# A change to a kernel

A Trainium2 kernel in Tile for eight cores. Each change is traced through the code before it is run; then its result is given, and at the end why.

## The inputs

From the reference program:

~~~python
D_MODEL = 1024
BATCH = 1
SEQ = 1024
DEPTH = 1
D_ATTN = D_MODEL // 2
HEAD_DIM_A = 64
N_HEADS_A = D_ATTN // HEAD_DIM_A
DILATED_BRANCHES = ((128, 1), (512, 4), (2048, 16))
BAND_BLOCK = 128
D_MLSTM = D_MODEL // 2
N_HEADS_M = 4
HEAD_DIM_M = D_MLSTM // N_HEADS_M
CONV_WIDTH = 4
MLSTM_CHUNK = 128
D_MIX = D_ATTN + D_MLSTM
PROJ_WIDTHS = (D_ATTN, D_ATTN, D_ATTN, D_MLSTM, D_MLSTM, D_MLSTM, N_HEADS_M, N_HEADS_M)
N_EXPERTS = 32
TOP_K = 4
D_EXPERT = D_MODEL
SWIGLU_LIMIT = 7.0
SWIGLU_ALPHA = 1.702
MOE_BLOCK = 128
DEEPNORM_ALPHA = (2 * DEPTH) ** 0.25
DEEPNORM_BETA = (8 * DEPTH) ** -0.25
LN_EPS = 1e-5
RMS_EPS = 1e-6
kernel_name = "hymba_dilated_mlstm_moe_deepnorm"
~~~

The reference program's inputs, by name, type and shape, before any split over the cores:

~~~text
x: bfloat16 [1, 1024, 1024]
w_in: bfloat16 [1, 1024, 3080]
conv_w: bfloat16 [1, 4, 512]
conv_b: bfloat16 [1, 512]
w_mq: bfloat16 [1, 4, 128, 128]
w_mk: bfloat16 [1, 4, 128, 128]
b_igate: bfloat16 [1, 4]
b_fgate: bfloat16 [1, 4]
mnorm_g: bfloat16 [1, 512]
w_out: bfloat16 [1, 1024, 1024]
ln1_g: bfloat16 [1, 1024]
ln1_b: bfloat16 [1, 1024]
w_router: bfloat16 [1, 1024, 32]
b_router: bfloat16 [1, 32]
w_gate: bfloat16 [1, 32, 1024, 1024]
b_gate: bfloat16 [1, 32, 1024]
w_up: bfloat16 [1, 32, 1024, 1024]
b_up: bfloat16 [1, 32, 1024]
w_down: bfloat16 [1, 32, 1024, 1024]
b_down: bfloat16 [1, 32, 1024]
ln2_g: bfloat16 [1, 1024]
ln2_b: bfloat16 [1, 1024]
~~~

## The kernel

This version passes the check below. Parts that the changes do not touch are left out, as marked.

~~~python
import numpy as np
import concourse.bass as bass
from concourse import mybir
from concourse.replica_groups import PhysicalAddress, get_dma_mask_from_physical, logical_to_physical_core_id
BF = mybir.dt.bfloat16
F32 = mybir.dt.float32
U32 = mybir.dt.uint32
I32 = mybir.dt.int32
CAP = 256
SYNC = mybir.DependencyInfo(mybir.DependencyClass.Sync, mybir.DependencyReason.SCHED_ONLY)
ALU = mybir.AluOpType
ACT = mybir.ActivationFunctionType
AX = mybir.AxisListType
# ... lines 14 to 67 left out
def kernel(tc, ins, outs):
# ... lines 69 to 76 left out
    x = ins["x"]
    w_in = ins["w_in"]
# ... lines 79 to 83 left out
    with tc.sbuf_pool(name="wpool", bufs=4) as wpool, tc.sbuf_pool(name="keep", bufs=1) as keep, tc.sbuf_pool(name="b16", bufs=2) as b16p:
        psc = tc.psum_pool(name="ps", bufs=6)
        psp = psc.__enter__()
        poc = tc.psum_pool(name="po", bufs=2)
        pop = poc.__enter__()
# ... lines 89 to 94 left out
        idb = idt[:]
# ... lines 96 to 115 left out
        blk128 = cf[:, 516:524]
# ... lines 117 to 127 left out
        V = keep.tile([128, 8, 4, 5], BF, name="V")
# ... lines 129 to 131 left out
        mx_ = mix.__enter__()
        b2c = tc.sbuf_pool(name="b2", bufs=16)
        b2p = b2c.__enter__()
        f4c = tc.sbuf_pool(name="f4", bufs=2)
        f4p = f4c.__enter__()
        ptp = tc.sbuf_pool(name="ptp", bufs=3)
        ptpool = ptp.__enter__()
        s2c = tc.sbuf_pool(name="s2", bufs=4)
        s2p = s2c.__enter__()
# ... lines 141 to 148 left out
        def keep_busy(n, src):
            for i in range(n):
                nc.tensor.matmul(spin[:], src[:, 0:128], src[:, 0:512], start=True, stop=True, skip_group_check=True)
# ... lines 152 to 155 left out
        xs = b16p.tile([128, 8, 1024], BF, name="xs", tag="b16")
        xT = b16p.tile([128, 8, 1024], BF, name="xT", tag="b16")
# ... lines 158 to 171 left out
        for o, nm, k in ((0, "b_gate", 32), (32, "b_up", 32), (64, "b_down", 32), (96, "mnorm_g", 4), (100, "ln1_g", 8), (108, "ln1_b", 8),
                         (116, "conv_w", 4), (120, "conv_b", 1)):
            src = ins[nm][0]
# ... lines 175 to 178 left out
        nc.scalar.dma_start(out=big[:, 0:1], in_=ins["b_igate"][0].partition_broadcast(128), allow_slow_non_contiguous=True)
        nc.scalar.dma_start(out=big[:, 1:2], in_=ins["b_fgate"][0].partition_broadcast(128), allow_slow_non_contiguous=True)
# ... lines 181 to 185 left out
        nc.sync.dma_start(out=wmqk[:, 0, :], in_=ins["w_mq"][0, 0])
        nc.sync.dma_start(out=wmqk[:, 1, :], in_=ins["w_mk"][0, 0])
# ... lines 188 to 191 left out
        nc.sync.dma_start(out=wr[:], in_=ins["w_router"][0].rearrange("(k p) c -> p k c", p=128))
        nc.sync.dma_start(out=brt[:], in_=ins["b_router"][0].partition_broadcast(128))
        nc.sync.dma_start(out=xo[:], in_=x[0, bass.ds(pid * 128, 128), :])
        def xpose(t):
            p = ps(BF, [128, 8, 128])
            for d in range(8):
                nc.tensor.transpose(p[:, d, :], xs[:, t, 128 * d:128 * d + 128], idb)
# ... lines 199 to 211 left out
        nc.tensor.transpose(pcol[:], rows[:], idb)
# ... lines 213 to 231 left out
        def score(o, q, k, mask, first):
            nc.tensor.matmul(o, idb, mask, start=first, stop=False, skip_group_check=True)
            nc.tensor.matmul(o, q, k, start=False, stop=True, skip_group_check=True)
        def p1_local(g):
# ... lines 236 to 243 left out
            if g == 0:
                nc.vector.reduce_max(mxs[:, 0:1], p[:, 0, 128:256], axis=AX.X)
                nc.vector.reduce_max(mxs[:, 1:2], p[:, 1, :], axis=AX.X)
            else:
                nc.vector.reduce_max(mxs[:, 2 * g:2 * g + 2], p[:], axis=AX.X)
        def p1_four():
# ... lines 250 to 252 left out
            nc.vector.reduce_max(mxs[:, 8:12], p[:], axis=AX.X)
        def p1_four2(g):
# ... lines 255 to 258 left out
            nc.vector.reduce_max(mxs[:, 12 + 2 * g:14 + 2 * g], p[:], axis=AX.X)
        def p1_eight(g):
# ... lines 261 to 264 left out
            nc.vector.reduce_max(mxs[:, 16 + 4 * g:20 + 4 * g], p[:], axis=AX.X)
        keep_busy(3, xs[:, 3])
        qkproj(0)
        mm_ = tc.manual_schedule(engines={mybir.EngineType.PE, mybir.EngineType.DVE, mybir.EngineType.Activation})
        mm_.__enter__()
# ... lines 270 to 275 left out
        mm_.__exit__(None, None, None)
        for w in range(4):
            nc.vector.tensor_scalar(dg[:, w, :], idb, cols[:, 116 + w:117 + w], None, ALU.mult)
        wo = b16p.tile([128, 8, 1024], BF, name="wo", tag="b16")
        nc.sync.dma_start(out=wo[0:64], in_=ins["w_out"][0, 0:512, :].rearrange("(s p) c -> p s c", p=64))
        nc.sync.dma_start(out=wo[64:128], in_=ins["w_out"][0, 512:1024, :].rearrange("(s p) c -> p s c", p=64))
        for tl, nm in ((g1, "ln1_g"), (b1, "ln1_b"), (g2, "ln2_g"), (b2, "ln2_b")):
            nc.sync.dma_start(out=tl[:], in_=ins[nm][0].partition_broadcast(128))
        wts = {}
        def load_w(i, pool, halves=(0, 1)):
            e, nm = i // 3, ("w_gate", "w_up", "w_down")[i % 3]
            if (e, nm) not in wts:
                wts[e, nm] = pool.tile([128, 8, 1024], BF, name="wt", tag="b16" if pool is b16p else "wt")
            return [nc.sync.dma_start(out=wts[e, nm][:, 4 * hf:4 * hf + 4, :],
                                      in_=ins[nm][0, e, 512 * hf:512 * hf + 512, :].rearrange("(k p) c -> p k c", p=128)) for hf in halves]
        for i in range(4):
            load_w(i, wpool)
# ... lines 293 to 302 left out
        nc.vector.tensor_tensor(sel, idb[0:48, 0:16], idb[0:48, 16:32], ALU.add)
        nc.vector.tensor_tensor(sel, sel, idb[0:48, 32:48], ALU.add)
# ... lines 305 to 310 left out
        def gates_lf(pg):
# ... lines 312 to 316 left out
            nc.vector.scalar_tensor_tensor(lf, gf, 0.0, t1, ALU.min, ALU.subtract)
            nc.vector.memset(lfp[:, 0:1], 0.0)
            nc.vector.tensor_tensor_scan(lfp[:, 1:8], lf[:, 0:7], zer[:].to_broadcast([128, 7]), 0.0, ALU.add, ALU.add)
        def gates_sum():
            pG = ps(F32, [128, 8])
            nc.tensor.matmul(pG[:], tri_f, lf, start=True, stop=False, skip_group_check=True)
            nc.tensor.matmul(pG[:], ones_f, lfp, start=False, stop=True, skip_group_check=True)
            nc.vector.tensor_copy(G, pG[:])
            nc.vector.tensor_tensor(bj, gi, G, ALU.subtract)
            r1 = gs[:, 2:4, :].rearrange("p a b -> p (a b)")
            nc.vector.tensor_copy(T3[:, 0:16], GB[:])
            nc.vector.tensor_tensor(r1, GB[:], T3[:, 0:16], ALU.subtract)
            nc.vector.tensor_copy(T3[:, 16:32], r1)
            nc.vector.tensor_tensor(T3[:, 32:48], r1, T3[:, 16:32], ALU.subtract)
        def gates_rows():
            p = ps()
            nc.tensor.matmul(p[0:48, 0:128], T3, idb, start=True, stop=True)
# ... lines 334 to 341 left out
        def conv(h):
            hs = slice(512 * h, 512 * h + 512)
# ... lines 344 to 350 left out
            nc.vector.scalar_tensor_tensor(xcT[:, hs], pc[:], cols[:, 120:121], sg[:], ALU.add, ALU.mult)
# ... lines 352 to 359 left out
        def vtok_a():
            p1 = ps(BF, [128, 8, 128])
            for t in range(8):
                nc.tensor.transpose(p1[:, t, :], vT[:, 128 * t:128 * t + 128], idb)
            nc.scalar.copy(va[:, 0, :, 0:64], p1[:, :, 0:64])
            return p1
        def vtok_b():
            p2 = ps(BF, [128, 2, 8, 64])
            for r in range(4):
                for b in range(2):
                    nc.tensor.transpose(p2[:, 0, 2 * r + b, :], vT[0:64, bass.ds(r + 512 * b, 128, step=4)], idb[0:64, 0:64])
            for b in range(8):
                nc.tensor.transpose(p2[:, 1, b, :], vT[0:64, bass.ds(b, 128, step=8)], idb[0:64, 0:64])
# ... lines 373 to 380 left out
        def bc_pe(h):
            bcs[h] = ps(F32, [128, 4, 128]), ps(F32, [128, 4, 128])
            for k, pp in enumerate(bcs[h]):
                for c in range(4):
                    o = 8 * k + 4 * h + c
                    nc.tensor.matmul(pp[:, c, :], sel[:, o:o + 1].to_broadcast([48, 128]), T3T, start=c == 0, stop=c == 3, skip_group_check=True)
        def bc_dve(h):
            pbb, pGb = bcs[h]
            carry = Bb[:, 3, 127:128] if h else zer[:]
            nc.vector.tensor_tensor_scan(Bb[:, 4 * h:4 * h + 4, :].rearrange("p c t -> p (c t)"), pbb[:].rearrange("p c t -> p (c t)"),
                                         carry.to_broadcast([128, 512]), 0.0, ALU.max, ALU.max)
            nc.vector.scalar_tensor_tensor(negm[:, 4 * h:4 * h + 4, :], pGb[0:64], -1.0, Bb[0:64, 4 * h:4 * h + 4, :], ALU.mult, ALU.subtract)
        def bpost():
            nc.vector.tensor_copy(Bend[:], Bb[:, :, 127])
            nc.vector.tensor_tensor(wcol_[:], bj[:], Bend[:], ALU.subtract)
            nc.vector.tensor_tensor(dcol[:, 1:8], Bend[:, 0:7], Bend[:, 1:8], ALU.subtract)
        def bpost2(hh):
            for h in (hh,):
                Xh = s2p.tile([128, 4, 128], F32, name="X", tag="s2")
                Rh = s2p.tile([128, 4, 128], F32, name="R", tag="s2")
                for c in range(4):
                    nc.vector.scalar_tensor_tensor(Xh[:, c, :], mTf, bj[:, 4 * h + c:4 * h + c + 1], Bb[:, 4 * h + c, :], ALU.add, ALU.subtract)
                c0 = 1 if h == 0 else 0
                nc.gpsimd.tensor_tensor(Rh[:, c0:4, :], Bend[:, 4 * h + c0 - 1:4 * h + 3].unsqueeze(2).to_broadcast([128, 4 - c0, 128]), Bb[:, 4 * h + c0:4 * h + 4, :], ALU.subtract)
# ... lines 405 to 410 left out
        def rowmax():
            pmx = ps(F32, [128, 2, 8])
            for r in range(4):
                for b in range(2):
                    nc.tensor.matmul(pmx[:, 0, 4 * b:4 * b + 4], perm2[:, r, :], rh2[:, 4 * b + r, :], start=r == 0 and b == 0, stop=r == 3, skip_group_check=True)
            for b in range(8):
                nc.tensor.matmul(pmx[:, 1, :], perm3[:, b, :], rh3[:, b, :], start=False, stop=b == 7, skip_group_check=True)
            nc.vector.tensor_tensor(mt[:], mxs[:, 0:8], pmx[:, 0, :], ALU.max)
            nc.vector.tensor_tensor(mtb[:], mt[:], pmx[:, 1, :], ALU.max)
        def maxrow(h):
            p = ps()
            for b in range(4):
                nc.tensor.matmul(p[0:1, 128 * b:128 * b + 128], mtb[:, 4 * h + b:4 * h + b + 1], idb, start=b == 0, stop=b == 3, skip_group_check=True)
# ... lines 424 to 428 left out
        def pv(h, o, vt, pt):
            nc.tensor.matmul(o, vt, pt, start=opened[h], stop=False, skip_group_check=True)
# ... lines 431 to 457 left out
        def S(g):
            cur, tot = groups[g]
            p = ps()
            for (kk, qq, mm, vt, outsl, n), off in cur:
                score(p[:, off:off + n], kk, qq, mm, off == 0)
# ... lines 463 to 465 left out
        def PV(g):
            cur, pt = groups[g]
            for (kk, qq, mm, vt, outsl, n), off in cur:
# ... lines 469 to 477 left out
        def qkm(h):
            hs = slice(512 * h, 512 * h + 512)
            p = ps()
            nc.tensor.matmul(p[:], wmqk[:, 0, :], xcT[:, hs], start=True, stop=True)
            nc.scalar.mul(qm[:, hs], p[:], 128.0 ** -0.5)
            p = ps()
            nc.tensor.matmul(p[:], wmqk[:, 1, :], xcT[:, hs], start=True, stop=True)
            nc.vector.tensor_copy(km[:, hs], p[:])
            p = ps(F32, [128, 4, 128])
            for c in range(4):
                nc.tensor.matmul(p[:, c, :], xcT[:, 512 * h + 128 * c:512 * h + 128 * c + 128], wmqk[:, 1, :], start=c == 0, stop=True, skip_group_check=True)
# ... lines 489 to 510 left out
        def weights():
            nc.scalar.activation(wcol_[:], wcol_[:], ACT.Exp)
            nc.scalar.activation(dcol[:, 1:8], dcol[:, 1:8], ACT.Exp)
            nc.gpsimd.tensor_tensor(vw[:], vm[:], wcol_[:].unsqueeze(2).to_broadcast([128, 8, 128]), ALU.mult)
# ... lines 515 to 522 left out
        def state(h):
            p = ps(F32, [128, 4, 128])
            for c in range(4 * h, min(7, 4 * h + 4)):
                nc.tensor.matmul(p[:, c % 4, :], kt[:, c, :], vw[:, c, :], start=c % 4 == 0, stop=True, skip_group_check=True)
# ... lines 527 to 536 left out
        def intra(h):
            p = ps(F32, [128, 4, 128])
            for c in range(4 * h, 4 * h + 4):
                nc.tensor.matmul(p[:, c % 4, :], km[:, 128 * c:128 * c + 128], qm[:, 128 * c:128 * c + 128], start=c % 4 == 0, stop=True, skip_group_check=True)
# ... lines 541 to 545 left out
        def router_pool():
            nc.gpsimd.tensor_tensor(gwr, wr[:], g1c.unsqueeze(2).to_broadcast([128, 8, 32]), ALU.mult)
            nc.gpsimd.tensor_tensor(gb_wr[:, :, 32:64], wr[:], b1c.unsqueeze(2).to_broadcast([128, 8, 32]), ALU.mult)
# ... lines 549 to 555 left out
        def hm_num(h):
            p = ps(F32, [128, 4, 128])
            for c in range(4 * h, 4 * h + 4):
                nc.tensor.matmul(p[:, c % 4, :], vm[:, c, :], PT[:, c, :], start=c % 4 == 0, stop=c == 0, skip_group_check=True)
                if c:
                    nc.tensor.matmul(p[:, c % 4, :], Cb[:, c, :], qs[:, c, :], start=False, stop=True, skip_group_check=True)
# ... lines 562 to 570 left out
        def la_out(h):
            hs = slice(512 * h, 512 * h + 512)
# ... lines 573 to 575 left out
            nc.vector.tensor_tensor(snd[0:64, hs], po[h][0:64, :], la[:], ALU.mult)
        assert len(groups) == 9, len(groups)
        mm_ = tc.manual_schedule(engines={mybir.EngineType.PE, mybir.EngineType.DVE, mybir.EngineType.Activation, mybir.EngineType.Pool})
        mm_.__enter__()
# ... lines 580 to 584 left out
        nc.vector.tensor_tensor(rh2[:], mxs[:, 8:16].unsqueeze(2).to_broadcast([128, 8, 4]), own2.unsqueeze(1).to_broadcast([128, 8, 4]), ALU.mult)
        p1_eight(0)
        p1_eight(1)
        nc.vector.tensor_tensor(rh3[:], mxs[:, 16:24].unsqueeze(2).to_broadcast([128, 8, 8]), own3.unsqueeze(1).to_broadcast([128, 8, 8]), ALU.mult)
# ... lines 589 to 599 left out
        S(0)
        S(1)
# ... lines 602 to 619 left out
        S(2)
# ... lines 621 to 623 left out
        S(3)
# ... lines 625 to 629 left out
        S(4)
# ... lines 631 to 635 left out
        S(5)
        PV(3)
        PV(4)
        h0 = hm_num(0)
        S(6)
        PV(5)
        hm_div(0, *h0)
        S(7)
        h1 = hm_num(1)
        PV(6)
        S(8)
        router_pe()
        PV(7)
        la_out(0)
        hm_div(1, *h1)
        PV(8)
        la_out(1)
        mm_.__exit__(None, None, None)
        dump("snd", snd[:])
        warm = ps()
        def busy(n, src):
            for i in range(n):
                nc.tensor.matmul(warm[:], idb, src, start=True, stop=True, skip_group_check=True)
        mm_ = tc.manual_schedule(engines={mybir.EngineType.PE})
        mm_.__enter__()
        busy(7, zt[:, 0:512])
        busy(4, snd[:, 0:512])
        rcv = b2t([128, 8, 128], "rcv")
        with tc.collective(replica_groups=GROUPS, shared_outs=[rcv[:]], sems=1) as cc:
            inc = cc.remote_dma_broadcast_einops(rcv[:], snd[:].rearrange("p (s t) -> p s t", s=8), remote_sem=cc.sems[0],
                                                 rearrange="R p S t -> S p R t")
            cc.wait_inc(cc.sems[0], inc, acquire=[rcv[:]])
        epsr = mx_.tile([128, 1], F32, name="epsr")
        nc.vector.memset(epsr[:], 1e-6)
        mm_.__exit__(None, None, None)
        mm_ = tc.manual_schedule(engines={mybir.EngineType.PE, mybir.EngineType.DVE, mybir.EngineType.Activation})
        mm_.__enter__()
        sq = b2t([128, 8, 128], "sq")
        rs = b2t([128, 4, 128], "rs")
        rsl = s2p.tile([128, 4, 128], F32, name="rsl", tag="s2")
        rc2 = b2t([128, 8, 128], "rc2")
        hm = b2t([128, 8, 128], "hm")
        nc.gpsimd.tensor_copy(rc2[0:64], rcv[0:64])
        psss = [ps(F32, [128, 2, 128]) for _ in range(2)]
        S4_ = [slice(0, 4), slice(4, 8)]
        sqis = [nc.vector.tensor_tensor(sq[64:128, S4_[g]], rcv[64:128, S4_[g]], rcv[64:128, S4_[g]], ALU.mult) for g in range(2)]
# ... lines 682 to 688 stand in the diff
                for i in range(2):
                    nc.tensor.matmul(psss[g][:, h, :], ones_o[64:128, :], sq[64:128, 4 * g + 2 * h + i, :], start=(h == 0 and i == 0), stop=i == 1, skip_group_check=True)
        busy(5, rcv[:, 0:4, :])
        for g in range(2):
            nc.vector.tensor_tensor(hm[64:128, S4_[g]], rcv[64:128, S4_[g]], gm[64:128, S4_[g]], ALU.mult)
        for g in range(2):
            nc.scalar.activation(rsl[64:128, 2 * g:2 * g + 2], psss[g][64:128], ACT.Ln, bias=epsr[64:128])
            nc.scalar.activation(rs[64:128, 2 * g:2 * g + 2], rsl[64:128, 2 * g:2 * g + 2], ACT.Exp, scale=-0.5)
            nc.vector.tensor_tensor(rc2[64:128, S4_[g]].rearrange("p (h i) t -> p h i t", i=2), hm[64:128, S4_[g]].rearrange("p (h i) t -> p h i t", i=2),
                                    rs[64:128, 2 * g:2 * g + 2].unsqueeze(2).to_broadcast([64, 2, 2, 128]), ALU.mult)
        st1 = mx_.tile([128, 2, 6], F32, name="st1")
        hT = f4t([128, 8, 128], "hT")
        z = f4t([128, 1024], "z")
        pys = [ps(), ps()]
        def wout(h, g):
            for s in range(4 * g, 4 * g + 4):
                nc.tensor.matmul(pys[h][:], rc2[:, s, :], wo[:, s, 512 * h:512 * h + 512], start=s == 0, stop=s == 7)
# ... lines 706 to 712 stand in the diff
                nc.tensor.transpose(pt_[:, d, :], z[:, 512 * h + 128 * d:512 * h + 128 * d + 128], idf)
            nc.scalar.copy(hT[:, 4 * h:4 * h + 4], pt_[:])
        pl = ps(F32, [128, 32])
        def router(h):
            for d in range(4 * h, 4 * h + 4):
                nc.tensor.matmul(pl[:], hT[:, d, :], gwr[:, d, :], start=d == 0, stop=d == 7)
        wout(0, 0)
        wout(1, 0)
        wout(0, 1)
        resid(0)
# ... lines 723 to 730 stand in the diff
        rstd1 = mx_.tile([128, 1], F32, name="rstd1")
        nc.scalar.activation(rstd1[:], mv1[:, 1:2], ACT.Ln, bias=epsl[:])
        nc.scalar.activation(rstd1[:], rstd1[:], ACT.Exp, scale=-0.5)
        nmu = mx_.tile([128, 1], F32, name="nmu")
        nc.vector.tensor_scalar(nmu[:], mv1[:, 0:1], -1.0, None, ALU.mult)
        zg1 = hres
        lg = mx_.tile([128, 32], F32, name="lg")
        v8 = mx_.tile([128, 8], F32, name="v8")
        H = [slice(512 * h, 512 * h + 512) for h in range(2)]
        nc.vector.scalar_tensor_tensor(zg1[:, H[0]], z[:, H[0]], mv1[:, 0:1], g1[:, H[0]], ALU.subtract, ALU.mult)
        nc.vector.scalar_tensor_tensor(hb[:, H[0]], zg1[:, H[0]], rstd1[:], b1[:, H[0]], ALU.mult, ALU.add)
        nc.vector.scalar_tensor_tensor(lg[:], cg[:], nmu[:], pl[:], ALU.mult, ALU.add)
        nc.vector.scalar_tensor_tensor(lg[:], lg[:], rstd1[:], cbr[:], ALU.mult, ALU.add)
        nc.vector.max(v8[:], lg[:])
        nm = mx_.tile([128, 1], F32, name="nm")
        nc.vector.tensor_scalar(nm[:], v8[:, 0:1], -1.0, None, ALU.mult)
        ex = mx_.tile([128, 32], F32, name="ex")
        last_exp = nc.scalar.activation(ex[:], lg[:], ACT.Exp, bias=nm[:])
        nc.scalar.preload_act_table_set("sigmoid_and_others")
        nc.vector.scalar_tensor_tensor(zg1[:, H[1]], z[:, H[1]], mv1[:, 0:1], g1[:, H[1]], ALU.subtract, ALU.mult)
        gsum = mx_.tile([128, 1], F32, name="gsum")
        nc.vector.scalar_tensor_tensor(gts[:], lg[:], v8[:, 3:4], ex[:], ALU.is_ge, ALU.mult, accum_out=gsum[:])
        nc.vector.reciprocal(gsum[:], gsum[:])
        last_g = nc.vector.tensor_scalar(gts[:], gts[:], gsum[:], None, ALU.mult)
        nc.vector.scalar_tensor_tensor(hb[:, H[1]], zg1[:, H[1]], rstd1[:], b1[:, H[1]], ALU.mult, ALU.add)
        nc.vector.scalar_tensor_tensor(hres[:], zg1[:], rstd1[:], b1[:], ALU.mult, ALU.add)
        mm_.__exit__(None, None, None)
        dump("gts", gts[:])
        dump("h", hres[:])
        nc.gpsimd.tensor_copy(V[:], vals)
        s2c.__exit__(None, None, None)
        ptp.__exit__(None, None, None)
        f4c.__exit__(None, None, None)
        b2c.__exit__(None, None, None)
        mix.__exit__(None, None, None)
        poc.__exit__(None, None, None)
        psc.__exit__(None, None, None)
        with tc.sbuf_pool(name="w2", bufs=1) as w2, tc.sbuf_pool(name="moe", bufs=1) as mo, tc.sbuf_pool(name="moe2", bufs=2) as mo2, \
                tc.sbuf_pool(name="sp", bufs=3) as sp, \
                tc.psum_pool(name="psg", bufs=2) as psg, tc.psum_pool(name="psd", bufs=4) as psd, tc.psum_pool(name="pst", bufs=2) as pst:
            NE = (mybir.EngineType.PE, mybir.EngineType.DVE, mybir.EngineType.Activation)
            bias3 = mo.tile([128, 96], F32, name="bias3")
            nc.scalar.copy(bias3[:], cols[:, 0:96])
            nc.scalar.activation(bias3[:, 32:64], cols[:, 32:64], ACT.Identity, bias=1.0)
            def wb(e):
                return lambda j, t: wts[e, ("w_gate", "w_up", "w_down")[j]][:, :, 128 * t:128 * t + 128], lambda j, t: bias3[:, 32 * j + 8 * e + t:32 * j + 8 * e + t + 1]
            gw = mo.tile([128, 8, CAP], BF, name="gw")
            uw = mo.tile([128, 8, CAP], BF, name="uw")
            sw = mo.tile([128, 8, CAP], BF, name="sw")
            yw = mo.tile([128, 8, CAP], BF, name="yw")
            for tl in (gw, uw):
                nc.scalar.mul(tl[:].rearrange("p a b -> p (a b)"), cb[:, 1024:3072], 0.0)
            for tl in (sw, yw):
                nc.gpsimd.memset(tl[:], 0.0)
            xg = [mo.tile([128, 1024], BF, name=f"xg{k}") for k in range(8)]
            G4 = mo.tile([128, 8, 4], F32, name="G4")
            M4 = mo.tile([128, 8, 4], BF, name="M4")
            pos = mo.tile([128, 8, 4], F32, name="pos")
            gat = mo.tile([128, 8], F32, name="gat")
# ... lines 790 to 795 stand in the diff
                                     skip_group_check=True)
            def index(sx, ixo, gto, ac, n=2):
                nc.vector.tensor_tensor(ac, sx[:, 0:n, 4], slot_neg[:, 0:n], ALU.mult)
                nc.vector.tensor_tensor(ac, ac, sx[:, 0:n, 0], ALU.add)
                nc.vector.tensor_tensor(sx[:, 0:n, 4], sx[:, 0:n, 1], slot_hi[:, 0:n], ALU.add)
                nc.vector.tensor_tensor(ixo, ac, sx[:, 0:n, 4], ALU.add)
                nc.vector.tensor_tensor(gto, sx[:, 0:n, 2], sx[:, 0:n, 3], ALU.add)
            with tc.collective(replica_groups=GROUPS, shared_outs=[gall[:], hall[0:1024, :]], sems=3) as cc:
                i0 = cc.remote_dma_broadcast_einops(hall[0:1024, 0:256], hb[:, 0:256], remote_sem=cc.sems[2], repeat="R p c -> S (R p) c")
                i1 = cc.remote_dma_broadcast_einops(gall[:], gts[:], remote_sem=cc.sems[0], repeat="R p c -> S p R c")
                i2 = cc.remote_dma_broadcast_einops(hall[0:1024, 256:1024], hb[:, 256:1024], remote_sem=cc.sems[1], repeat="R p c -> S (R p) c")
                cc.wait_inc(cc.sems[0], i1, acquire=[gall[:]])
                cc.wait_inc(cc.sems[2], i0, acquire=[hall[0:1024, 0:256]])
# ... lines 809 to 815 stand in the diff
            for r in range(7):
                nc.tensor.matmul(pp[:, r + 1:8, :], ones_b, M4[:, r:r + 1, :].to_broadcast([128, 7 - r, 4]), start=False, stop=r == 6, skip_group_check=True)
            pcn = pst.tile([1, 4], F32, name="pcn", tag="pst")
# ... lines 819 to 828 stand in the diff
            def find(e, S, sx):
                pidx = psd.tile([128, 2, 5], F32, name="pidx", tag="psd")
                for h in range(2):
                    slots(S, pidx[:, h, :], e, h, 0)
                return lambda: nc.vector.tensor_copy(sx[:], pidx[:])
            def locate(e, sx):
                sl = slice(2 * e, 2 * e + 2)
                index(sx, ix[:, sl], gat[:, sl], acol[:, sl])
            def new_S():
                return sp.tile([128, 8, CAP], BF, name="S"), mo2.tile([128, 2, 5], F32, name="sx")
            def gather(k):
                return nc.gpsimd.indirect_dma_start(out=xg[k][:], out_offset=None, in_=hall[:, :],
                                                    in_offset=bass.IndirectOffsetOnAxis(ap=ix[:, k:k + 1], axis=0))
            def dyn(ap, rr, eng):
                return ap.shape_from_register(rr[eng]) if rr else ap
            def tr(xs_, both=True):
                xgT = mo2.tile([128, 8, CAP], BF, name="xgT")
                evict = []
                for h, xh in enumerate(xs_):
                    p = pst.tile([128, 8, 128], BF, name="pt", tag="pst")
                    for d in range(8):
                        nc.tensor.transpose(p[:, d, :], xh[:, 128 * d:128 * d + 128], idb)
                    evict.append((xgT[:, :, 128 * h:128 * h + 128], p))
                def finish():
                    for o, p in evict:
                        if both:
                            nc.vector.tensor_copy(o[:, 0:4], p[:, 0:4])
                            nc.scalar.copy(o[:, 4:8], p[:, 4:8])
                        else:
                            nc.vector.tensor_copy(o, p[:])
                return xgT, finish
            def gu(W3, bias, t, xgT, W, rr, pre=(), post=()):
                p = psg.tile([128, 2, CAP], F32, name="pg", tag="psg")
                for j in range(2):
                    for d in range(8):
                        nc.tensor.matmul(dyn(p[:, j, 0:W], rr, "PE"), W3(j, t)[:, d], dyn(xgT[:, d, 0:W], rr, "PE"),
                                         start=(j == 0 and d == 0), stop=d == 7, skip_group_check=True)
                g, u, s = gw[:, t, 0:W], uw[:, t, 0:W], sw[:, t, 0:W]
                for f in pre:
                    f()
                nc.vector.tensor_scalar(dyn(g, rr, "DVE"), dyn(p[:, 0, 0:W], rr, "DVE"), bias(0, t), 7.0, ALU.add, ALU.min)
                nc.scalar.activation(dyn(u, rr, "ACT"), dyn(p[:, 1, 0:W], rr, "ACT"), ACT.Identity, bias=bias(1, t))
                nc.scalar.activation(dyn(s, rr, "ACT"), dyn(g, rr, "ACT"), ACT.Sigmoid, scale=1.702)
                for f in post:
# ... lines 873 to 880 left out
                pre = {2: p01[:1], 4: p23[:1], 6: p45[:1], 7: p6[:1]}
                post = {2: p01[1:2], 3: p01[2:], 4: p23[1:2], 5: p23[2:], 6: p45[1:2], 7: (p45[2], p6[1])}
                for t in range(8):
                    gu(W3, bias, t, xgT, W, rr, pre.get(t, ()), post.get(t, ()))
                    mid(t)
                last()
                for f in (p7[0], p6[2], p7[1], p7[2]):
                    f()
            def dn(W3, bias, dts, W, rr):
                pd = {}
                def mm(dt, ts):
                    if dt not in pd:
                        pd[dt] = psd.tile([128, 512], F32, name="pd", tag="psd")
                    for t in ts:
                        nc.tensor.matmul(dyn(pd[dt][:, 0:W], rr, "PE"), W3(2, dt)[:, t], dyn(sw[:, t, 0:W], rr, "PE"),
                                         start=t == 0, stop=t == 7)
                def out_(dt):
                    nc.scalar.activation(dyn(yw[:, dt, 0:W], rr, "ACT"), dyn(pd[dt][:, 0:W], rr, "ACT"), ACT.Identity, bias=bias(2, dt))
                for dt in dts[:3]:
                    mm(dt, range(7))
                for dt in dts[:3]:
                    mm(dt, [7])
                    out_(dt)
                for dt in dts[3:]:
                    mm(dt, range(8))
                    out_(dt)
            def fin(e, c, blocks):
                prev = dve = mul = None
                for h, gcol, icol, ye in blocks:
                    p = pst.tile([128, 4, 128], BF, name="pf", tag="pst")
                    for d in range(4):
                        nc.tensor.transpose(p[:, d, :], yw[:, 4 * c + d, 128 * h:128 * h + 128], idb)
                    o = ye[:, 512 * c:512 * c + 512]
                    if h == 0:
                        dve = nc.vector.tensor_scalar(o, p[:].rearrange("p a b -> p (a b)"), gcol, None, ALU.mult)
                    else:
                        mul = nc.scalar.mul(o, p[:].rearrange("p a b -> p (a b)"), gcol)
                    sc = nc.gpsimd.indirect_dma_start(out=ypart[c][:, :], out_offset=bass.IndirectOffsetOnAxis(ap=icol, axis=0),
                                                      in_=o, in_offset=None, compute_op=ALU.add)
                    if prev is not None:
                        tc.declare_no_dep(sc.ins, prev.ins, reason="the two blocks of an expert hold different rows")
                    prev = sc
                return dve, mul
            def blocks(e):
# ... lines 925 to 937 stand in the diff
                    left = nc.values_load(rem[:].rearrange("o a b -> o (a b)")[:, bass.ds(k, 1)], min_val=-1024, max_val=1024,
# ... lines 939 to 946 stand in the diff
                            nc.vector.tensor_copy(bd_[:, j, :], bias3[:, bass.ds(e * 8 + 32 * j, 8)])
                        pd_ = mo2.tile([128, 8], F32, name="pd_")
                        nc.vector.tensor_scalar(pd_[:], pos[:, :, bass.ds(e, 1)].squeeze(2), blk128[:, bass.ds(k % 6 + 2, 1)], None, ALU.subtract)
                        Vd = mo2.tile([128, 8, 5], BF, name="Vd")
                        nc.vector.tensor_copy(Vd[:], V[:, :, bass.ds(e, 1), :].squeeze(2))
                        S = sp.tile([128, 8, CAP], BF, name="S")
                        for r in range(8):
                            nc.vector.tensor_scalar(S[:, r, 0:128], iota_c[:, 0:128], pd_[:, r:r + 1], None, ALU.is_equal)
                        pidx = psd.tile([128, 1, 5], F32, name="pidx", tag="psd")
                        for r in range(8):
                            nc.tensor.matmul(pidx[:, 0, :], S[:, r, 0:128], Vd[:, r, :], start=r == 0, stop=r == 7)
                        sx = mo2.tile([128, 2, 5], F32, name="sx")
                        nc.vector.tensor_copy(sx[:, 0:1], pidx[:])
                        index(sx, ixf[:], gatf[:], acf[:], 1)
                        nc.gpsimd.indirect_dma_start(out=xf[:], out_offset=None, in_=hall[:, :],
                                                     in_offset=bass.IndirectOffsetOnAxis(ap=ixf[:], axis=0))
                        xt, fx = tr([xf])
                        fx()
                        def wcols(nm, t):
                            return ins[nm][0, bass.ds(e, 1), :, bass.ds(128 * t, 128)].rearrange("o (k p) c -> p (o k) c", p=128)
                        n = 128
                        with tc.For_i(0, 8, 1) as t:
                            w = w2.tile([128, 2, 8, 128], BF, name="wf", tag="wt")
                            p = psg.tile([128, 2, CAP], F32, name="pg", tag="psg")
                            for j, nm in enumerate(("w_gate", "w_up")):
                                nc.sync.dma_start(out=w[:, j], in_=wcols(nm, t), allow_slow_non_contiguous=True)
                                for d in range(8):
                                    nc.tensor.matmul(p[:, j, 0:n], w[:, j, d, :], xt[:, d, 0:n], start=(j == 0 and d == 0), stop=d == 7, skip_group_check=True)
                            g, u, sg = gw[:, 0, 0:n], uw[:, 0, 0:n], gw[:, 1, 0:n]
                            nc.vector.tensor_scalar(g, p[:, 0, 0:n], bd_[:, 0, bass.ds(t, 1)], 7.0, ALU.add, ALU.min)
                            nc.scalar.activation(u, p[:, 1, 0:n], ACT.Identity, bias=bd_[:, 1, bass.ds(t, 1)])
                            nc.scalar.activation(sg, g, ACT.Sigmoid, scale=1.702)
                            nc.vector.tensor_scalar(u, u, -6.0, 8.0, ALU.max, ALU.min)
                            nc.vector.tensor_tensor(u, u, g, ALU.mult)
                            nc.vector.tensor_tensor(sw[:, bass.ds(t, 1), 0:n].squeeze(1), sg, u, ALU.mult)
                        with tc.For_i(0, 8, 1) as t:
                            w = w2.tile([128, 8, 128], BF, name="wf", tag="wt")
                            p = psd.tile([128, 512], F32, name="pd", tag="psd")
                            nc.sync.dma_start(out=w[:], in_=wcols("w_down", t), allow_slow_non_contiguous=True)
                            for d in range(8):
                                nc.tensor.matmul(p[:, 0:n], w[:, d, :], sw[:, d, 0:n], start=d == 0, stop=d == 7)
                            nc.scalar.activation(yw[:, bass.ds(t, 1), 0:n].squeeze(1), p[:, 0:n], ACT.Identity, bias=bd_[:, 2, bass.ds(t, 1)])
# ... lines 989 to 1005 stand in the diff
                S2, sx2 = new_S()
                onehot(2, S2, 0, 8)
                return S2, sx2
            def fetch(e, sx):
                locate(e, sx)
                for k in range(2 * e, 2 * e + 2):
                    gather(k)
            engs = {"PE": nc.tensor, "DVE": nc.vector, "ACT": nc.scalar}
            regs = []
            def extent(e):
                n = nc.values_load(cnt[:, e:e + 1], engines=NE, min_val=1, max_val=CAP,
                                   skip_runtime_bounds_check_because="the count is clamped to 1..CAP when it is written")
                rr = {}
                for nm, en in engs.items():
                    rr[nm] = en.shape_register(e)
                    en.move_shape([rr[nm]], [[(1, n)]])
                regs.append(rr)
            man = tc.manual_schedule(engines=set(NE))
            man.__enter__()
            S2, sx2 = early()
            extent(0)
            xt, fx = tr(xg[0:2])
            take2 = find(2, S2, sx2)
            fx()
            take2()
            fetch(2, sx2)
            S3, sx3 = new_S()
            onehot(3, S3, 0, 8)
            for e in range(4):
                nxt = []
                def mid(t):
                    if e and t in (1, 2):
                        fin(e - 1, t - 1, blocks(e - 1))
                    if e == 0 and t == 1:
                        find(3, S3, sx3)()
                        fetch(3, sx3)
                    if t == 4 and e < 3:
                        extent(e + 1)
                def last():
                    if e < 3:
                        nxt.extend(tr(xg[2 * e + 2:2 * e + 4], both=False))
                gate_up(*wb(e), xt, CAP, regs[e], mid, last)
                if nxt:
                    xt, fx = nxt
                if e < 3:
                    fx()
                    dn(*wb(e), range(8), CAP, regs[e])
                for i in ((7, 8, 9), (10, 11), (), ())[e]:
                    load_w(i, b16p if i == 11 else wpool)
            man.__exit__(None, None, None)
            rsum_ = b16p.tile([128, 2, 8, 512], BF, name="rsum", tag="b16")
            oall_ = w2.tile([128, 8, 1024], BF, name="oall", tag="wt")
            rsum = [rsum_[:, c] for c in range(2)]
            zh, zl = xg[0], xg[1]
            with tc.collective(replica_groups=GROUPS, shared_outs=[rsum[0][:], rsum[1][:]], shared_ins=[ypart[0][:, :], ypart[1][:, :]], sems=2) as cc:
                incs = []
                for c in range(2):
                    dn(*wb(3), range(4 * c, 4 * c + 4), CAP, regs[3])
                    last_dve, last_mul = fin(3, c, blocks(3))
                    if c:
                        with tc.issue_after(last_mul.ins):
                            nc.scalar.preload_act_table_set("natural_log_exp_and_others")
                    incs.append(cc.remote_dma_broadcast_einops(rsum[c][:], ypart[c][0:1024, :], remote_sem=cc.sems[c],
                                                               rearrange="R (S p) c -> S p R c"))
                for c in range(2):
                    cc.wait_inc(cc.sems[c], incs[c], acquire=[rsum[c][:]], acquire_for_writing=[ypart[c][:, :]])
            with tc.issue_after(last_dve.ins):
                nc.vector.tensor_scalar(zh[:], hres[:], ALPHA, None, ALU.mult)
                dzl = nc.vector.scalar_tensor_tensor(zl[:], hres[:], ALPHA, zh[:], ALU.mult, ALU.subtract)
            with tc.issue_after(dzl.ins):
                nc.vector.memset(oall_[:], 0.0)
            st = mo.tile([128, 3, 6], F32, name="st")
            spans = [(0, 0, 512), (1, 0, 256), (1, 256, 512)]
            pzs = []
            for c, a, b in spans:
                p = psd.tile([128, 512], F32, name="pz", tag="psd")
                for i, r in enumerate((zh, zl)):
                    nc.tensor.matmul(p[:, 0:b - a], idb, r[:, 512 * c + a:512 * c + b], start=i == 0, stop=False, skip_group_check=True)
                pzs.append(p[:, 0:b - a])
            for k, (c, a, b) in enumerate(spans):
                for r in range(8):
                    nc.tensor.matmul(pzs[k], idb, rsum[c][:, r, a:b], start=False, stop=r == 7, skip_group_check=True)
                if c == 0:
                    warm = psg.tile([128, 512], F32, name="warm", tag="psg")
                    for r in range(6):
                        nc.tensor.matmul(warm[:], idb, rsum[0][:, r, :], start=True, stop=True, skip_group_check=True)
                nc.vector.bn_stats(st[:, k, :], pzs[k])
            mv = mo.tile([128, 2], F32, name="mv")
            nc.vector.bn_aggr(mv[:], st[:].rearrange("p a b -> p (a b)"))
            nmu = mo.tile([128, 1], F32, name="nmu")
            nc.vector.tensor_scalar(nmu[:], mv[:, 0:1], -1.0, None, ALU.mult)
            rstd = mo.tile([128, 1], F32, name="rstd")
            nmr = mo.tile([128, 1], F32, name="nmr")
            ob = mo.tile([128, 1024], BF, name="ob")
            with tc.manual_schedule(engines={mybir.EngineType.DVE, mybir.EngineType.Activation}):
# ... lines 1101 to 1105 left out
                nc.vector.tensor_scalar(ob[:, 768:1024], pzs[2], mv[:, 0:1], rstd[:], ALU.subtract, ALU.mult)
# ... lines 1107 to 1111 left out
            with tc.collective(replica_groups=GROUPS, shared_outs=[oall_[:]], sems=4) as cc:
                for arm in tc.SwitchCoreId([mybir.EngineType.Pool], n=128):
# ... lines 1114 to 1129 left out
~~~

## The check

Each version is built for the chip and then run in the instruction-level simulator with its race detector on. The run must end, and the outputs must be finite and agree with the reference within bounds. A version can fail by a data race, a semaphore race, a deadlock, NaN or inf, wrong values, a read of memory that it has not written, or a refusal by the build. The simulator fills memory that was never written with NaN and refuses most reads of bytes that still belong to an earlier tile. Tile gives a tile its slot at its first write; tiles of one tag take their slots in the order in which the code first writes them, while other ready work may be reordered; a deadlock over slots is found when the kernel is built.

## Change 1, to the kernel above

~~~diff
--- before.py
+++ after.py
@@ -682,7 +682,7 @@
         hz = nc.sync.dma_start(out=hall[1024:1280, :].rearrange("(t p) c -> p t c", p=128), in_=zt[:].unsqueeze(1).to_broadcast([128, 2, 1024]))
         zeros = [nc.sync.dma_start(out=ypart[hh][0:1024, :].rearrange("(t p) c -> p t c", p=128), in_=zt[:, 0:512].unsqueeze(1).to_broadcast([128, 8, 512]))
                  for hh in range(2)]
-        for dma in [hz] + zeros + load_w(4, b16p, (0,)):
+        for dma in [hz] + zeros:
             tc.add_manual_dep(dma.ins, sqis[0].ins.name, SYNC, reason="the exchange of the features goes first")
         for g in range(2):
             for h in range(2):
@@ -706,7 +706,6 @@
         def resid(h):
             hs = slice(512 * h, 512 * h + 512)
             nc.vector.scalar_tensor_tensor(z[:, hs], xo[:, hs], ALPHA, pys[h][:], ALU.mult, ALU.add)
-            nc.vector.bn_stats(st1[:, h, :], z[:, hs])
         def ztr(h):
             pt_ = ps(F32, [128, 4, 128])
             for d in range(4):
@@ -723,8 +722,10 @@
         wout(1, 1)
         ztr(0)
         resid(1)
+        ztr(1)
+        for h in range(2):
+            nc.vector.bn_stats(st1[:, h, :], z[:, 512 * h:512 * h + 512])
         router(0)
-        ztr(1)
         router(1)
         mv1 = mx_.tile([128, 2], F32, name="mv1")
         nc.vector.bn_aggr(mv1[:], st1[:].rearrange("p a b -> p (a b)"))
@@ -790,6 +791,7 @@
             ix = mo.tile([128, 8], U32, name="ix")
             acol = mo.tile([128, 8], F32, name="acol")
             cnt = mo.tile([1, 8], I32, name="cnt")
+            rem = mo.tile([1, 4, 6], I32, name="rem")
             def slots(S, pidx, e, h, k0):
                 for r in range(8):
                     nc.tensor.matmul(pidx, S[:, r, 128 * h:128 * h + 128], V[:, r, e, :], start=(r == 0 and h == 0), stop=r == 7,
@@ -809,7 +811,7 @@
                 cc.wait_inc(cc.sems[1], i2, acquire=[hall[0:1024, 256:1024]])
             nc.vector.tensor_copy(G4[:], gall[:, :, bass.ds(pid * 4, 4)])
             m4 = nc.vector.tensor_scalar(M4[:], G4[:], 0.0, None, ALU.is_gt)
-            for dma in load_w(4, b16p, (1,)):
+            for dma in load_w(4, b16p, (0,)):
                 tc.add_manual_dep(dma.ins, m4.ins.name, SYNC, reason="the exchange of h goes first")
             pp = pst.tile([128, 8, 4], F32, name="pp", tag="pst")
             nc.tensor.matmul(pp[:], tri_s, M4[:], start=True, stop=False, skip_group_check=True)
@@ -819,10 +821,8 @@
             for r in range(8):
                 nc.tensor.matmul(pcn[:], ones_b[:, 0:1], M4[:, r, :], start=r == 0, stop=r == 7)
             nc.vector.scalar_tensor_tensor(pos[:], pp[:], 1.0, M4[:], ALU.add, ALU.mult)
-            nc.vector.tensor_copy(V[:, :, :, 2], G4[:])
-            nc.vector.tensor_tensor(V[:, :, :, 3], G4[:], V[:, :, :, 2], ALU.subtract)
-            nc.vector.tensor_scalar(cnt[:, 0:4], pcn[:], 1.0, float(CAP), ALU.max, ALU.min)
-            nc.vector.reduce_max(cnt[:, 4:5], pcn[:], axis=AX.X)
+            nc.gpsimd.tensor_copy(V[:, :, :, 2], G4[:])
+            nc.gpsimd.tensor_tensor(V[:, :, :, 3], G4[:], V[:, :, :, 2], ALU.subtract)
             def onehot(e, S, r0, r1):
                 for r in range(r0, r1):
                     nc.vector.tensor_scalar(S[:, r, :], iota_c, pos[:, r, e:e + 1], None, ALU.is_equal)
@@ -925,13 +925,29 @@
                 return [(h, gat[:, 2 * e + h:2 * e + h + 1], ix[:, 2 * e + h:2 * e + h + 1], xg[2 * e + h]) for h in range(2)]
             S0 = sp.tile([128, 8, CAP], BF, name="S")
             sx0 = mo.tile([128, 2, 5], F32, name="sx0")
+            man = tc.manual_schedule(engines=set(NE) | {mybir.EngineType.Pool})
+            man.__enter__()
             onehot(0, S0, 0, 8)
-            find(0, S0, sx0)()
+            take0 = find(0, S0, sx0)
+            nc.vector.tensor_scalar(cnt[:, 0:4], pcn[:], 1.0, float(CAP), ALU.max, ALU.min)
+            nc.vector.reduce_max(cnt[:, 4:5], pcn[:], axis=AX.X)
+            nc.vector.tensor_tensor(rem[:], pcn[:].unsqueeze(2).to_broadcast([1, 4, 6]), blk128[0:1, 2:8].unsqueeze(1).to_broadcast([1, 4, 6]), ALU.subtract)
+            take0()
+            locate(0, sx0)
+            for k in range(2):
+                gather(k)
+            S, sx = new_S()
+            onehot(1, S, 0, 8)
+            find(1, S, sx)()
+            locate(1, sx)
+            for k in range(2, 4):
+                last_gather = gather(k)
+            for dma in load_w(4, b16p, (1,)) + load_w(5, b16p) + load_w(6, w2):
+                tc.add_manual_dep(dma.ins, last_gather.ins.name, SYNC, reason="the gathers go first")
+            man.__exit__(None, None, None)
             ixf = mo.tile([128, 1], U32, name="ixf")
             gatf = mo.tile([128, 1], F32, name="gatf")
             acf = mo.tile([128, 1], F32, name="acf")
-            rem = mo.tile([1, 4, 6], I32, name="rem")
-            nc.vector.tensor_tensor(rem[:], pcn[:].unsqueeze(2).to_broadcast([1, 4, 6]), blk128[0:1, 2:8].unsqueeze(1).to_broadcast([1, 4, 6]), ALU.subtract)
             nmax = nc.values_load(cnt[:, 4:5], min_val=0, max_val=1024, skip_runtime_bounds_check_because="a count of the 1024 tokens")
             with tc.If(nmax > CAP):
                 with tc.For_i(0, 24, 1) as k:
@@ -939,8 +955,8 @@
                                           skip_runtime_bounds_check_because="a count of the 1024 tokens less a multiple of 128 up to 896")
                     with tc.If(left > 0):
                         e = k // 6
-                        xf = xg[0]
-                        for kk in range(1, 8):
+                        xf = xg[7]
+                        for kk in range(4, 7):
                             nc.gpsimd.memset(xg[kk][:, 0:1], 0.0)
                         bd_ = mo2.tile([128, 3, 8], F32, name="bd_")
                         for j in range(3):
@@ -989,17 +1005,6 @@
                         for c in range(2):
                             fin(0, c, [(0, gatf[:], ixf[:], xf)])
             def early():
-                locate(0, sx0)
-                for k in range(2):
-                    gather(k)
-                S, sx = new_S()
-                onehot(1, S, 0, 8)
-                find(1, S, sx)()
-                locate(1, sx)
-                for k in range(2, 4):
-                    last_gather = gather(k)
-                for dma in load_w(5, b16p) + load_w(6, w2):
-                    tc.add_manual_dep(dma.ins, last_gather.ins.name, SYNC, reason="the gathers go first")
                 warm = pst.tile([128, 512], F32, name="warm", tag="pst")
                 for i in range(6):
                     nc.tensor.matmul(warm[:], idb, S[:, 0:2, :], start=True, stop=True, skip_group_check=True)
~~~

### Trace

**Step 1. The hunks in order.**
- Hunk 1: `load_w(4, b16p, (0,))` leaves the mixing section. It touches tag `b16`.
- Hunks 2 and 3: both `bn_stats` into `st1` move behind `ztr(1)`, and `router(0)` moves after them. They touch `st1`, `z` and the PE order.
- Hunk 4: `rem` [1,4,6] I32 is created earlier in `mo`.
- Hunk 5: the DMA behind `m4` becomes half 0 of weight 4 instead of half 1.
- Hunk 6: two writes of `V` go to GpSimd, and the `cnt` writes leave.
- Hunk 7: a manual section with Pool now holds one-hot 0, `cnt`, `rem`, the gathers 0 to 3, one-hot 1, and the loads 4 (half 1), 5 and 6. It stands before the `If`. It touches tags `S`, `sx`, `psd`, `b16` and `wt` of `w2`.
- Hunk 8: the fallback uses `xf = xg[7]` and clears `xg[4..6]`.
- Hunk 9: `early()` loses the moved lines, keeps the `warm` matmuls that read `S`, and then makes `S2`.

**Step 2. Does tag `b16` still rotate?** The pool has two slots. First writes run `xs`, `xT`, `wo`, weight 4, weight 5, weight 11, `rsum`. Weight 4 is now first written behind `m4`, still before weight 5. It takes the slot of `xT`, and weight 5 takes the slot of `wo`, whose last readers are `wout(1, 1)`. Both halves of weight 4 are still loaded, `(0,)` and then `(1,)`, before `gate_up` of expert 1. The order is unchanged.

**Step 3. Does `st1` still reach `bn_aggr`?** `bn_stats` for h=0 reads `z[:, 0:512]` from `resid(0)`, and for h=1 it reads 512:1024 from `resid(1)`. Both are emitted before `bn_aggr`. On PE, `ztr(1)` reads the z that `resid(1)` wrote, and `router(0)` starts the sum at d=0 with `router(1)` closing it at d=7. The transposes go to `pt_`, a different PSUM tile from `pl`. Nothing breaks.

**Step 4. Are the two GpSimd operations legal?** `G4` is F32 in `mo` and `V` is in `keep`, so both are SBUF. GpSimd may not touch PSUM, and these do not. The second reads `V[:, :, :, 2]` on the same partitions that the first wrote, and Tile adds the wait in any case. The later `slots` matmuls read `V` as a tracked dependency.

**Step 5. `rem` and `cnt`.** `pcn` is PSUM, and `tensor_tensor` on DVE takes it with `blk128` from SBUF, so there is one PSUM input. `rem` is written before the `values_load` inside the loop. `pcn` sits in `pst` with two slots beside `pp`. Its last reader stands before the next `pst` tile, so no slot is held too long.

**Step 6. Are the gathered rows kept through the fallback?** Gathers 0 to 3 fill `xg[0..3]` before the `If`. The fallback gathers into `xg[7]` and clears columns of `xg[4]`, `xg[5]` and `xg[6]`. `range(4, 7)` is 4, 5, 6, so with `xf` all four not yet used are covered. `fetch(2)` and `fetch(3)` refill 4 to 7 later. The rows of experts 0 and 1 survive.

**Step 7. Slots of `S`.** `sp` has three: `S0`, the S of expert 1, and the fallback's S. `S2` takes the slot of `S0`, whose readers are done. That rotation works by itself. Which tile the name `S` denotes in `early()` is a separate question, for step 9.

**Step 8. Tag `wt` of `w2`: who holds its only slot during the fallback?** The pool is `tc.sbuf_pool(name="w2", bufs=1)`. `load_w(6, w2)` runs `pool.tile([128, 8, 1024], BF, name="wt", tag="b16" if pool is b16p else "wt")`, so the tag is `wt`. Its index is i=6, so e=2 and the name is `w_gate`.

Trace of first writes before the change: in the `If`, `w = w2.tile([128, 2, 8, 128], BF, name="wf", tag="wt")`, then `w = w2.tile([128, 8, 128], ... tag="wt")` in the second loop. Afterwards came weight 6 inside `early()`, and at the end `oall_`. Each user finished before the next one wrote.

Trace after the change:
- Weight 6 is first written by the DMAs behind `last_gather`, in the manual section before the `If`. It takes slot 0 of 1.
- The fallback's first `wf` is next in code order and needs slot 0. It must wait for the release of weight 6.
- The release of weight 6 depends on all its accessors. These are the matmuls `W3(j, t)[:, d]` with j=0 in `gate_up(*wb(2), ...)`: 8 values of t times 8 of d, the third pass of `for e in range(4)`.
- These matmuls stand after the `If` in the code, in the manual PE order opened by `man = tc.manual_schedule(engines=set(NE))`. They also need expert 2's rows in `xg[4]` and `xg[5]`, which `fetch(2, sx2)` gathers after the fallback's `memset` of the same tiles.

Can the scheduler put weight 6 behind the fallback? No: tiles of one tag are first written in the order of the code, and weight 6 comes first. Can a false `If` avoid it? No: the body is traced and scheduled whatever the count is, as one discrete unit, and its slot has to be found at the build. Do the matmuls of expert 2 come ahead of the block? The PE order, which begins with the `warm` matmuls that read the fallback's `S`, and the data path through `xg[4]` both forbid it. The cycle is: `wf` waits for the release of weight 6, that release waits for gate 2, and gate 2 waits for the block that contains `wf`.

**Step 9. What does `S` mean in `early()`?** `S` was local to `early()` through `S, sx = new_S()`. Those lines are now in the kernel body, so `early()` takes `S` from the enclosing scope at the time of the call. Between the two, the traced `If` body executes `S = sp.tile([128, 8, CAP], BF, name="S")`. Python runs that body while tracing, so the name is rebound. The six `warm` matmuls read `S[:, 0:2, :]`, columns 0 to 255. The fallback writes only `S[:, r, 0:128]`, and only if the branch is taken. Columns 128 to 255 are never written under that tile. This is a second fault, a read of unwritten memory, but it would be met only when the instructions run or are checked after scheduling.

**Step 10. Remaining places.** `psd` has four slots. `pidx` of experts 0 and 1 are both read by their copies before the fallback takes more. The `sx` tiles have two slots in `mo2`, and `locate(1, sx)` reads expert 1's before the rebinding. The manual Pool order places gathers 0 and 1 after `locate(0, sx0)`, and Tile waits on `ix`. None of these adds a fault.

**Step 11. Weighing.** Two faults stand. The slot cycle over tag `wt` with one buffer exists on every schedule and is found when the kernel is built. The read of the rebound `S` needs a schedule first, so it ranks second. The forecast is a deadlock over the slot of `w2` between weight 6 and the fallback's `wf`, reported at build.

Verdict before the run: it deadlocks (chance of passing: 3 in 100).

### Result

The version deadlocked.

~~~text
concourse.bass_interp.DeadlockException: Deadlock detected!
Tile wt_1877 (needed by I-1878, InstDMACopy from kernel.py::289) is waiting for a slot of tag 'wt' (without tag= or offset=, a tile's tag is its name) of pool 'wpool' (bufs=4); all of that tag's slots are held by wt_359, wt_362, wt_365, wt_368.
Tile wf_1395 (needed by I-1311, BassTileConditionalBlock from kernel.py::952) is waiting for a slot of tag 'wt' of pool 'w2' (bufs=1); all of that tag's slots are held by wt_1297.
Tile wt_2215 (needed by I-2216, InstDMACopy from kernel.py::289) is waiting for a slot of tag 'b16' of pool 'b16' (bufs=2); all of that tag's slots are held by wt_1187, wt_1294.
If the tiles on a line above must be live at the same time, raise bufs= for their tag or give some of them another tag.
Core 0, ins I-1466, InstMatmult from kernel.py::1010 deadlocked waiting for instruction I-1345, InstTensorScalarPtr from kernel.py::970 to complete in instruction I-1466
Core 0, ins I-1466, InstMatmult from kernel.py::1010 deadlocked waiting for instruction I-1344, InstTensorScalarPtr from kernel.py::970 to complete in instruction I-1466
Core 0, ins I-1466, InstMatmult from kernel.py::1010 deadlocked waiting for instruction I-1455, InstMatmult from kernel.py::912 to start in instruction I-1466
Core 0, ins I-1467, InstMatmult from kernel.py::1010 deadlocked waiting for instruction I-1455, InstMatmult from kernel.py::912 to start in instruction I-1467
Core 0, ins I-1467, InstMatmult from kernel.py::1010 deadlocked waiting for instruction I-1466, InstMatmult from kernel.py::1010 to start in instruction I-1467
Core 0, ins I-1468, InstMatmult from kernel.py::1010
~~~

## Trying a fix

Step 8 found it: wf_1395, needed by the block I-1311 at line 952, waits on wt_1297, weight 6, in w2. Step 9's rebinding also shows: warm matmul I-1466 at 1010 waits on I-1345 at 970. Load 6 must follow the block, and warm needs expert 1's S.

~~~diff
--- before.py
+++ after.py
@@ -937,11 +937,11 @@
             for k in range(2):
                 gather(k)
-            S, sx = new_S()
-            onehot(1, S, 0, 8)
-            find(1, S, sx)()
+            S1, sx = new_S()
+            onehot(1, S1, 0, 8)
+            find(1, S1, sx)()
             locate(1, sx)
             for k in range(2, 4):
                 last_gather = gather(k)
-            for dma in load_w(4, b16p, (1,)) + load_w(5, b16p) + load_w(6, w2):
+            for dma in load_w(4, b16p, (1,)) + load_w(5, b16p):
                 tc.add_manual_dep(dma.ins, last_gather.ins.name, SYNC, reason="the gathers go first")
             man.__exit__(None, None, None)
@@ -1006,7 +1006,9 @@
                             fin(0, c, [(0, gatf[:], ixf[:], xf)])
             def early():
+                for dma in load_w(6, w2):
+                    tc.add_manual_dep(dma.ins, last_gather.ins.name, SYNC, reason="the gathers go first")
                 warm = pst.tile([128, 512], F32, name="warm", tag="pst")
                 for i in range(6):
-                    nc.tensor.matmul(warm[:], idb, S[:, 0:2, :], start=True, stop=True, skip_group_check=True)
+                    nc.tensor.matmul(warm[:], idb, S1[:, 0:2, :], start=True, stop=True, skip_group_check=True)
                 S2, sx2 = new_S()
                 onehot(2, S2, 0, 8)
~~~

Both wf tiles now come before weight 6 in the one slot of w2, so the block waits for nothing behind it. The warm matmuls read columns 0 to 255 of blocks 0 and 1 of S1, all written by onehot. No tile or byte is added; sp still has three slots. The remaining risk is an ordering fault in the new manual Pool section, or the dependency across the conditional block. Chance of passing: 77 in 100.

The patched version passed the check.

The run confirms the two mends together; neither was run alone, and the patched version was not run on a chip. The patch cures the fault for the check and gives up only the early load of weight 6; loads 4 and 5 stay before the block. "Load 6 must follow the block" is too strong: the message also offers another tag or a larger `bufs=`, whose space was not tested. Giving the fallback's `S` another name would also undo the rebinding; that was not run either.

## Why change 1 failed

The rule under the check decides the case: tiles of one tag are first written in code order, and a deadlock over slots is found at the build. Before the change `load_w(6, w2)` stood in `early()`, behind the fallback, so the `wf` tiles had the slot first and released it. The second fault has Python's rule: a name is looked up at the call, and `early()` had made its own `S` before.

On a chip. The build stops while the instructions are being ordered, so no program exists and nothing reaches a chip.

The trace in hindsight. The forecast was right. Step 8 decided it. Step 9 is borne out in part: the message has the `warm` matmuls waiting for DVE instructions of the fallback, so `S` was rebound, but the read of the unwritten columns 128 to 255 was never reached. The patched version reads `S1` and does not have that fault.

One clause of step 10 is loose: `locate` issues only `nc.vector` instructions, so the manual Pool order does not place the gathers after it. The wait on `ix`, which the same sentence names, does. Step 2's order of `b16` tiles agrees with weights 4 and 5 holding both slots when weight 11 waits; its assignment of the slots of `xT` and `wo` rested partly on left-out lines. The slot counts for `pst` in step 5 and for `psd` in step 10 are borne out by the patched version, which built and passed with those lines unchanged.

To carry over. When a prefetch is moved ahead of a conditional block, list every tile of its tag inside that block: if the block needs a slot of that tag, enough slots must come free without waiting for readers that stand after the block and that a fixed order or a data path keeps behind it. With one buffer, the prefetched tile alone can hold the block up. Also check whether traced Python inside the block rebinds a name used later.
